# A change to a kernel

A Trainium2 kernel in Tile. Each change is traced through the code before it is run; then its result is given, and at the end why.

## The inputs

From the reference program:

~~~python
D_MODEL = 1024
BATCH = 1
SEQ = 1024
DEPTH = 2
GRID_W = 64
CTX_LEN = 256
HEAD_DIM = 64
ATTN_HEADS = 8
ATTN_KV_HEADS = 2
ATTN_GROUP = ATTN_HEADS // ATTN_KV_HEADS
ATTN_WIDTH = ATTN_HEADS * HEAD_DIM
KV_WIDTH = ATTN_KV_HEADS * HEAD_DIM
ATTN_SCALE = HEAD_DIM ** -0.5
Q_BLOCK = 128
ROPE_THETA = 10000.0
HYENA_WIDTH = 256
HYENA_ORDER = 2
SHORT_CONV = 3
FILTER_BANDS = 16
FILTER_EMB = 1 + 2 * FILTER_BANDS
FILTER_HIDDEN = 64
HYENA_TARGET = 1e-2
HYENA_FAST_DECAY_PCT = 0.3
HYENA_SLOW_DECAY_PCT = 1.5
HYENA_MIN_DECAY = math.log(HYENA_TARGET) / HYENA_SLOW_DECAY_PCT
HYENA_MAX_DECAY = math.log(HYENA_TARGET) / HYENA_FAST_DECAY_PCT
GLA_HEADS = 4
GLA_DK = 32
GLA_DV = 64
GLA_K_WIDTH = GLA_HEADS * GLA_DK
GLA_V_WIDTH = GLA_HEADS * GLA_DV
GLA_GATE_RANK = 16
GLA_GATE_TAU = 16.0
GLA_CHUNK = 64
MIX_WIDTH = ATTN_WIDTH + HYENA_WIDTH + GLA_V_WIDTH
FFN_HIDDEN = -(-8 * D_MODEL // (3 * 256)) * 256
N_MOD = 6
NORM_EPS = 1e-6
IN_WIDTH = sum(IN_SPLITS)
~~~

The reference program's inputs, by name, type and shape:

~~~text
x: float32 [1, 1024, 1024]
c: float32 [1, 1024]
ctx: float32 [1, 256, 1024]
c_ctx: float32 [1024]
ada_w: float32 [2, 1024, 6144]
ada_b: float32 [2, 6144]
norm1_g: float32 [2, 1024]
w_in: float32 [2, 1024, 2336]
q_norm_g: float32 [2, 64]
k_norm_g: float32 [2, 64]
hy_conv_w: float32 [2, 3, 768]
hy_conv_b: float32 [2, 768]
filt_w1: float32 [2, 33, 64]
filt_b1: float32 [2, 64]
filt_w2: float32 [2, 64, 64]
filt_b2: float32 [2, 64]
filt_w3: float32 [2, 64, 1024]
filt_freq: float32 [2, 64]
hy_bias: float32 [2, 2, 256]
gla_gate_w: float32 [2, 2, 16, 128]
gla_gate_b: float32 [2, 2, 128]
out_norm_g: float32 [2, 1024]
w_out: float32 [2, 1024, 1024]
norm2_g: float32 [2, 1024]
ffn_w1: float32 [2, 1024, 2816]
ffn_w3: float32 [2, 1024, 2816]
ffn_w2: float32 [2, 2816, 1024]
final_norm_g: float32 [1024]
~~~

## The kernel

This version passes the check below. Parts that the changes do not touch are left out, as marked.

~~~python
import math
from contextlib import ExitStack
import numpy as np
import concourse.bass as bass
import concourse.tile as tile
from concourse import mybir
F32 = mybir.dt.float32
F32R = mybir.dt.float32r
BF16 = mybir.dt.bfloat16
U32 = mybir.dt.uint32
AF = mybir.ActivationFunctionType
ALU = mybir.AluOpType
AX = mybir.AxisListType
P = 128
D = 1024
KC = D // P
NLAT, NCTX = 1024, 256
NTOK = NLAT + NCTX
BLK = [(0, 512), (512, 512), (1024, 256)]
DEPTH = 2
HID = 2816
NHC = HID // P
EPS = 1e-6
TWO_PI = 2.0 * math.pi
MAGIC = 1.5 * 2.0 ** 23
C_Q, C_K, C_V, C_HY, C_GQ, C_GK, C_GV, C_GR, C_GF = 0, 512, 640, 768, 1536, 1664, 1792, 2048, 2304
R_ADAB, R_N1, R_N2, R_CW, R_CB, R_HB, R_GB, R_ON, R_END = 0, 48, 56, 64, 82, 88, 92, 94, 102
def _round12(a):
    b = np.asarray(a, np.float32).view(np.uint32).astype(np.uint64)
    b = (b + 0x7FF + ((b >> 12) & 1)) & ~np.uint64(0xFFF)
    return b.astype(np.uint32).view(np.float32)
def _hilo(m):
    m = np.asarray(m, np.float64)
    hi = _round12(m.astype(np.float32))
    lo = _round12((m - hi).astype(np.float32))
    return hi, lo
def _pk(m):
    t, k = m.shape
    return np.stack([x.reshape(t // P, P, k).transpose(1, 0, 2).reshape(P, -1) for x in _hilo(m)])
# ... lines 40 to 55 left out
    def half(L):
        k, s = np.arange(L // 2), np.arange(L // 2)
        return np.cos(np.pi * (2 * k[None] + 1) * (2 * s[:, None] + 1) / (2 * L))
# ... lines 59 to 88 left out
OFF = {}
# ... lines 90 to 93 left out
DFT_W = _o
HYB = {1024: 6, 512: 4, 256: 8, "my": 6, "spec": 3, "t": 2}
class Builder:
    def __init__(self, tc, A, out, dbg=None):
        self.tc, self.nc, self.A, self.out = tc, tc.nc, A, out
        self.dbg = dbg or {}
        self.uid = 0
        self.epoch, self.sines = None, []
    def nm(self, s):
        self.uid += 1
        return f"{s}_{self.uid}"
    def dump(self, name, ap):
        if name in self.dbg:
            self.nc.sync.dma_start(out=self.dbg[name], in_=ap)
    def pool(self, name, bufs=1, **kw):
        return self.tc.tile_pool(name=self.nm(name), bufs=bufs, **kw)
    def t(self, pool, shape, dt, tag, bufs=None):
        kw = {} if bufs is None else {"bufs": bufs}
        return pool.tile(shape, dt, name=self.nm(tag), tag=tag, **kw)
    def ps(self, role=None):
        role = self.role if role is None else role
        if role is None:
            role = self.cyc[self.nps % len(self.cyc)]
            self.nps += 1
        banks = self.banks[role]
        self.turn[role] = (self.turn[role] + 1) % len(banks)
        return self.psum.tile([P, 512], F32, name=self.nm("ps"), tag=f"ps{banks[self.turn[role]]}", bufs=1)
    def roles(self, *banks):
        self.banks, self.turn = banks, [-1] * len(banks)
    def act_table(self, name):
        if self.epoch is not None:
            self.epoch.__exit__(None, None, None)
        ins = self.nc.scalar.preload_act_table_set(name)
        self.tc.keep_in_program_order(ins)
        for i in self.sines:
            self.tc.add_manual_dep(ins.ins, i.ins.name,
                                   mybir.DependencyInfo(mybir.DependencyClass.NoSync, mybir.DependencyReason.DATA), reason="sine")
        self.sines = []
        self.epoch = self.tc.issue_after(getattr(ins, "ins", ins))
        self.epoch.__enter__()
    def mm(self, out, w, x, start, stop):
        self.nc.tensor.matmul(out, w, x, start=start, stop=stop)
    def mm3(self, out, w, x, start, stop):
        self.mm(out, w[0], x[0], start, False)
        self.mm(out, w[0], x[1], False, False)
        self.mm(out, w[1], x[0], False, stop)
    def tr(self, out, in_, n=P):
        self.nc.tensor.transpose(out, in_, self.ident[:n, :n])
    def lo(self, eng, out, x, hi):
        eng.tensor_tensor(out=out, in0=x, in1=hi.bitcast(F32), op=ALU.subtract)
    def rsqrt(self, pool, v, n, tag, eps=None, bufs=2):
        nc = self.nc
        r = self.t(pool, [P, 512], F32, tag, bufs)[:, :n]
        w = self.t(pool, [P, 512], F32, tag, bufs)[:, :n]
        if eps is None:
# ... lines 149 to 151 left out
        nc.scalar.activation(r, r, AF.Exp, scale=-0.5)
# ... lines 153 to 156 left out
    def setup(self, es):
        nc, tc, A = self.nc, self.tc, self.A
        self.role, self.nps, self.cyc = None, 0, (0, 1, 2, 3)
        self.roles((0, 1), (2, 3), (4, 5), (6, 7))
        self.psum = es.enter_context(tc.tile_pool(name="psum", bufs=8, space=bass.MemoryType.PSUM))
        self.const = es.enter_context(tc.tile_pool(name="const", bufs=1, side="right"))
        self.dram = es.enter_context(tc.tile_pool(name="dram", bufs=1, space=bass.MemoryType.DRAM))
# ... lines 164 to 181 left out
        self.mod = [self.t(cp, [P, 48, 2], F32, f"mod{l}") for l in range(DEPTH)]
# ... lines 183 to 185 left out
        self.gk_d = self.t(d, [2, P, NTOK], F32, "gk_d")
        self.gv_d = self.t(d, [P, 10, 256], F32, "gv_d")
        self.gqk_d = self.t(d, [2, P, NTOK], F32, "gqk_d")
        self.gr_d = self.t(d, [2, P, NTOK], F32, "gr_d")
        self.v_d = self.t(d, [P, 10, P], F32, "v_d")
        self.qT_d = self.t(d, [4, P, NTOK], F32, "qT_d")
        self.kT_d = self.t(d, [P, NTOK], F32, "kT_d")
        self.y_d = self.t(d, [8, P, NTOK], F32, "y_d")
        self.h_d = self.t(d, [8, P, NTOK], F32, "h_d")
        self.sp_d = [self.t(d, [2, 2, P, 18, P], F32, f"sp_d{l}") for l in range(DEPTH)]
        self.spc_d = self.t(d, [2, 2, P, 6, P], F32, "spc_d")
        self.f2_d = self.t(d, [2, 64, NTOK], F32, "f2_d")
    def vectors(self, vp, silb, ahead):
        nc, A = self.nc, self.A
        for srcs in ((("c", None, 8), ("c_ctx", None, 8)),
                     (("filt_b1", None, 1), ("filt_b2", None, 1), ("filt_freq", None, 1),
                      ("hy_conv_w", R_CW, 18), ("hy_conv_b", R_CB, 6), ("hy_bias", R_HB, 4), ("gla_gate_b", R_GB, 2),
                      ("out_norm_g", R_ON, 8), ("final_norm_g", None, 8)),
                     (("ada_b", R_ADAB, 48), ("norm1_g", R_N1, 8), ("norm2_g", R_N2, 8))):
# ... lines 205 to 229 left out
    def ada_bias(self, l, part, c0, n):
        r = R_ADAB + part * 8 + c0 // P
        m = part * 8 + c0 // P
        return self.mod[l][:, m:m + n, :], self.vec[l][:, r:r + n].unsqueeze(2).to_broadcast([P, n, 2])
    def ada_raw(self, l, part, k, wp):
        raw = self.t(wp, [P, D], F32, "ada", 6)
        self.ada_last = self.nc.sync.dma_start(out=raw, in_=self.A["ada_w"][l, k * P:(k + 1) * P, part * D:(part + 1) * D])
        return raw
    def ada_pe(self, l, part, wp, silb, ahead=()):
        nc = self.nc
        ps = [self.ps(), self.ps()]
# ... lines 241 to 246 left out
        for i in range(2):
# ... lines 248 to 256 left out
            nc.vector.tensor_tensor(out=out, in0=sums, in1=bias, op=ALU.add)
    def ada_dve(self, l, part, half, wp):
        nc = self.nc
        acc = [self.t(wp, [P, 512], F32, "acc", 2) for w in range(2)]
# ... lines 261 to 270 left out
        def finish():
            ps = self.ps()
            for w in range(2):
                self.mm(ps[64 * w:64 * w + 64], self.ones[:, :64], acc[w], True, True)
            rows = self.t(wp, [P, 512], F32, "nacc", 1)[:65]
            nc.scalar.copy(rows, ps[:65])
            ps = self.ps()[:, :4 * 65].rearrange("p (m r) -> p m r", m=4)
            for m in range(4):
                self.tr(ps[:, m], rows[:, m * P:(m + 1) * P], 65)
            out, bias = self.ada_bias(l, part, c0, 4)
            nc.vector.tensor_tensor(out=out, in0=ps[:, :, 0:65:64], in1=bias, op=ALU.add)
        return finish
    def norm_scale(self, l, which):
        nc = self.nc
        sc = self.mod[l][:, (1 if which == 1 else 4) * 8:(1 if which == 1 else 4) * 8 + 8, :]
        g = self.vec[l][:, (R_N1 if which == 1 else R_N2):(R_N1 if which == 1 else R_N2) + 8]
        a = self.t(self.const, [P, 8, 2], F32, f"nsc{l}{which}")
        nc.vector.tensor_scalar(out=a, in0=sc, scalar1=-0.5, scalar2=-0.5, op0=ALU.mult, op1=ALU.add)
        nc.vector.tensor_tensor(out=a, in0=a, in1=g.unsqueeze(2).to_broadcast([P, 8, 2]), op=ALU.mult)
        return a
    def square(self, h, k, n, tp, acc):
        nc = self.nc
        if k == 0:
            acc = self.t(tp, [P, 512], F32, "nacc", 1)[:, :n]
            nc.scalar.activation(acc, h[:, k, :], AF.Square)
            return acc
        sq = self.t(tp, [P, 512], F32, "nsq", 2)[:, :n]
        nc.scalar.activation(sq, h[:, k, :], AF.Square)
        nc.vector.tensor_tensor(out=acc, in0=acc, in1=sq, op=ALU.add)
        if k < KC - 1:
            return acc
        m = n // P
        ps = self.ps(1)[:, :m]
        for j in range(m):
            self.mm(ps[:, j:j + 1], acc[:, j * P:(j + 1) * P], self.onesd[:, 0:1], True, True)
        return self.inv_rms(ps, m, tp)
    def inv_rms(self, ps, m, tp):
        nc = self.nc
        r = self.t(tp, [P, 4], F32, "nrs", 3)[:, :m]
        nc.vector.tensor_scalar(out=r, in0=ps, scalar1=EPS, scalar2=None, op0=ALU.add)
        nc.gpsimd.tensor_tensor(out=r, in0=r, in1=self.mh[:, :m], op=ALU.pow)
        return r
    def spread(self, r, n, tp):
        dg = self.t(tp, [P, 4, P], F32, "nsq", 2)[:, :n // P]
        for j in range(n // P):
            self.nc.vector.tensor_scalar(out=dg[:, j], in0=self.ident, scalar1=r[:, j:j + 1], scalar2=-2.0, op0=ALU.mult, op1=ALU.mult)
        ps = self.ps(1)[:, :n]
        self.mm(ps, self.ones, dg.rearrange("p j t -> p (j t)"), True, True)
        return ps
    def norm_u(self, h, u, scale, shift, r, tp, pool=(), tags=("s", "acc")):
        nc = self.nc
        n = h.shape[2]
        for k in range(KC):
# ... lines 324 to 329 left out
            else:
                nc.scalar.activation(hi, x, AF.Identity, bias=shift[:, k:k + 1])
                nc.vector.scalar_tensor_tensor(out=lo, in0=x, scalar=shift[:, k:k + 1], in1=hi.bitcast(F32),
                                               op0=ALU.add, op1=ALU.subtract)
    def load_w(self, src, n=P, wp=None, raws=None, lo_eng=None):
        nc = self.nc
        raw = self.t(raws or self.wp, [P, KC, P], F32, "raw", 1)
        nc.sync.dma_start(out=raw[:, :, :n], in_=src.rearrange("(k p) c -> p k c", p=P))
        if wp:
            hl = self.t(wp, [P, 2, KC, P], F32R, "hl", 1)
        else:
            self.nhl = 1 - self.nhl
            hl = self.hl[:, self.nhl * 2048:self.nhl * 2048 + 2048].rearrange("p (s k c) -> p s k c", s=2, k=KC)
        self.split(raw[:, :, :n], hl[:, 0, :, :n], hl[:, 1, :, :n], lo_eng)
        return hl
    def split(self, raw, hi, lo, lo_eng=None):
        self.nc.scalar.copy(hi, raw)
        self.lo(lo_eng or self.nc.gpsimd, lo, raw, hi)
    def load_h(self, hp, xp):
        nc, A = self.nc, self.A
        self.h = [self.t(hp, [P, KC, n], F32, f"h{b}") for b, (o, n) in enumerate(BLK)]
        def load(tci):
            src = A["x"][0, tci * P:(tci + 1) * P] if tci < 8 else A["ctx"][0, (tci - 8) * P:(tci - 7) * P]
            x = self.t(xp, [P, D], F32, "x", 4)
            nc.sync.dma_start(out=x, in_=src)
            return x
# ... lines 356 to 380 left out
    def sin_arg(self, pool, ps, b, fr, n):
# ... lines 382 to 392 left out
        return o
    def filter_mlp(self, fp, up):
        nc, A = self.nc, self.A
        w1 = self.t(fp, [33, P], F32, "fw1")
        w2 = self.t(fp, [P, P], F32, "fw2")
# ... lines 398 to 406 left out
        for o, m in BLK:
# ... lines 408 to 413 left out
            nc.sync.dma_start(out=self.f2_d.rearrange("l p t -> (l p) t")[:, o:o + m], in_=h2)
    def load_dft(self, hp):
        dft = self.t(hp, [P, 2, DFT_W], F32R, "dft", 1)
        for c0, c1 in ((0, OFF["n512"]), (OFF["n512"], DFT_W)):
            for s in range(2):
                self.nc.gpsimd.dma_start(out=dft[:, s, c0:c1], in_=self.A["c_dft"][s][:, c0:c1])
        return dft
    def filter_body(self, l, kinds, fp):
        nc, A = self.nc, self.A
        def pg():
            return self.t(fp, [P, 1024], F32, "pg", 4)
        X = self.t(fp, [P, NTOK], F32R, "X", 1)
# ... lines 426 to 519 left out
        spectra(*prev)
    def start(self, hp, sp, up, tp, u):
        nc = self.nc
        self.roles((0, 1), (2, 3, 4), (5,), (6, 7))
# ... lines 524 to 526 left out
        raws = []
        def ahead():
            yield next(x)
            for k in range(6):
                yield raws.append(self.ada_raw(0, 1, k, sp))
# ... lines 532 to 538 left out
        for _ in mlp:
# ... lines 540 to 556 left out
    def phase1(self, l):
        nc, A = self.nc, self.A
        last = l == DEPTH - 1
        W = A["w_in"][l]
        with ExitStack() as es:
# ... lines 562 to 565 left out
            if l == 0:
                up = es.enter_context(self.pool("u", reuse_waits="tile"))
                hp = self.hpool.__enter__()
                with self.pool("n1", reuse_waits="tile") as tp, self.pool("start") as sp:
                    self.start(hp, sp, up, tp, u)
            else:
# ... lines 572 to 578 left out
            if l:
                self.auxp.__exit__(None, None, None)
            fc = self.pool("filt", reuse_waits="tile")
            fp = fc.__enter__()
            self.roles((0, 1), (2, 3, 4), (5, 6, 7))
            self.nmy = 2
            self.filter_body(l, "l" if last else "lc", fp)
            self.cyc = (2,)
            tpc = self.pool("t1", 2, side="right", reuse_waits="tile")
            tp = tpc.__enter__()
            def fm(c0, blocks, evict, n=P, hl=None):
                hl = hl or self.load_w(W[:, c0:c0 + n], n)
                for b in blocks:
                    ps = self.ps()[:n, :BLK[b][1]]
                    for k in range(KC):
                        self.mm3(ps, (hl[:, 0, k, :n], hl[:, 1, k, :n]), (u[b][:, 0, k, :], u[b][:, 1, k, :]), k == 0, k == KC - 1)
                    evict(b, ps)
# ... lines 596 to 603 left out
                def ev(b, ps, x=x):
                    nc.scalar.copy(x[:, pos[b]:pos[b] + BLK[b][1]], ps)
# ... lines 606 to 621 left out
                def evr(b, ps, g=g, e=e):
                    o, n = BLK[b]
                    gb = g[:, o:o + n]
                    self.log_sigmoid(e[:, o:o + n], gb, ps)
                    nc.scalar.activation(gb, gb, AF.Exp)
                    nc.vector.tensor_tensor(out=gb, in0=ps, in1=gb, op=ALU.mult)
                fm(C_GR + m * P, latb, evr)
                nc.sync.dma_start(out=self.gr_d[m][:, :nl], in_=g[:, :nl])
            for i, (c, blocks, n, scale) in enumerate(((C_GQ, latb, nl, 32.0 ** -0.5), (C_GK, allb, NTOK, 1.0))):
                x = self.t(tp, [P, NTOK + 4], F32, "cx")
                def evqk(b, ps, x=x, scale=scale):
                    o, n = BLK[b]
                    nc.scalar.activation(x[:, o:o + n], ps, AF.Copy, scale=scale)
                hl = self.load_w(W[:, c:c + P], P)
                if i:
                    fc.__exit__(None, None, None)
                    self.w1 = es.enter_context(self.pool("w1", 1, reuse_waits="tile"))
                    gv = self.load_tm([W[:, C_GV:C_GV + 256], W[:, C_GF:C_GF + 32]], self.w1)
                fm(c, blocks, evqk, hl=hl)
# ... lines 641 to 643 left out
            tpc.__exit__(None, None, None)
            with self.pool("t1q", 2, reuse_waits="tile") as tp:
                with self.pool("t1g", 2, reuse_waits="tile") as tg:
                    self.gla_prep(l, last, gv, tg, u)
                self.atp = self.pool("attn", side="right", reuse_waits="tile")
                self.qkv(l, last, W, tp, u)
                ap = self.atp.__enter__()
# ... lines 651 to 659 left out
    def open_w(self):
        self.wpc = self.pool("wts", 1, reuse_waits="tile")
        self.wp = self.wpc.__enter__()
        self.hl = self.t(self.wp, [P, 2 * 2048], F32R, "hl", 1)
        self.nhl = 0
    def close_w(self):
        self.wpc.__exit__(None, None, None)
    def open_u0(self):
        self.u0p = self.pool("u0", 1, reuse_waits="tile")
        self.up0 = self.u0p.__enter__()
    def norm1(self, l, b, r, up):
        w = 0 if b < 2 else 1
        u = self.norm1_u[b] = self.t(up if b else self.up0, [P, 2, KC, BLK[b][1]], F32R, f"u{b}")
        self.norm_u(self.h[b], u, self.n1a[:, :, w], self.mod[l][:, 0:8, w], r, self.aux, (1, 3, 5, 7))
    def load_tm(self, srcs, wp=None):
        nc = self.nc
        hl, o, i = None, 0, 0
# ... lines 677 to 688 left out
    def tm(self, u, hl, n, tci):
        b, o = min(tci // 4, 2), (tci % 4) * P
        ps = self.ps()[:, :n]
        for k in range(KC):
            x = (u[b][:, 0, k, o:o + P], u[b][:, 1, k, o:o + P])
            self.mm(ps, x[0], hl[:, 0, k, :n], k == 0, False)
            self.mm(ps, x[0], hl[:, 1, k, :n], False, False)
            self.mm(ps, x[1], hl[:, 0, k, :n], False, k == KC - 1)
        return ps
    def log_sigmoid(self, e, out, ps, m=None, b=None):
        nc = self.nc
        nc.scalar.activation(e, ps, AF.Abs, bias=0.0 if b is None else b)
        nc.scalar.activation(e, e, AF.Exp, scale=-1.0)
        nc.scalar.activation(e, e, AF.Ln, bias=1.0)
        if b is None:
            nc.vector.scalar_tensor_tensor(out=out, in0=ps, scalar=0.0, in1=e, op0=ALU.min, op1=ALU.subtract)
        else:
            nc.vector.tensor_scalar(out=m, in0=ps, scalar1=b, scalar2=0.0, op0=ALU.add, op1=ALU.min)
            nc.vector.tensor_tensor(out=out, in0=m, in1=e, op=ALU.subtract)
    def gla_prep(self, l, last, gv, tp, u):
        nc, A = self.nc, self.A
        v = self.vec[l]
        hl, n = gv
# ... lines 712 to 739 left out
        for d in range(2):
# ... lines 741 to 746 left out
            G = self.t(tp, [P, NTOK], F32, "t5", 3)
# ... lines 748 to 763 left out
            E = self.t(tp, [P, NTOK], F32, "t5", 3)
# ... lines 765 to 770 left out
    def qkv(self, l, last, W, tp, u):
        nc, A = self.nc, self.A
# ... lines 773 to 807 left out
        def feature_major(xs, dst, c0):
            n = len(xs) * P
            ps = self.ps()[:, :n]
            for j, x in enumerate(xs):
                self.tr(ps[:, j * P:(j + 1) * P], x)
            f = self.t(tp, [P, 512], F32, "hf")[:, :n]
            nc.scalar.copy(f, ps)
            nc.scalar.dma_start(out=dst[:, c0 * P:c0 * P + n], in_=f)
        hl, n = self.load_tm([W[:, C_K:C_K + 256]])
        V = self.t(tp, [P, 10, P], F32, "V", 1)
# ... lines 818 to 838 left out
    def headnorm(self, tp, o, chunk, b0, n, l, v=None, gate=None, q=None):
# ... lines 840 to 867 left out
    def attn_q(self, ap, h, ops, b):
# ... lines 869 to 871 left out
        nt = n // P
        raw = self.t(self.ap0, [P, 512], F32, "qd", 3)[:, :n]
# ... lines 874 to 877 left out
        Z = self.zt[self.nz % 4]
# ... lines 879 to 889 left out
        ps = self.ps(0)[:, :n]
# ... lines 891 to 894 left out
    def attn_o(self, ap, ops, b, Q):
# ... lines 896 to 898 left out
        X = self.ps(2)[:, :n]
        k0 = 0 if b < 2 else 8
        acc = [None, None]
# ... lines 902 to 922 left out
    def attention(self, l, last, ap, np_):
# ... lines 924 to 927 left out
        def queries(i):
            if i >= len(jobs):
                return None
            kvh, pr, b = jobs[i]
            if kvh not in ops:
                ops[kvh] = self.attn_kv(ap, kvh)
            return [self.attn_q(ap, kvh * 4 + pr * 2 + j, ops[kvh], b) for j in range(2)]
        Q = queries(0)
        yield
        for i, (kvh, pr, b) in enumerate(jobs):
# ... lines 938 to 940 left out
            Q = nxt
# ... lines 942 to 952 left out
            self.headnorm(np_, ot, kvh * 2 + pr, BLK[b][0], n, l, v=e)
    def hyena(self, l, last, hp, np_, dp):
        nc = self.nc
        self.nmy = self.hyb["my"]
        def load(n, t0, hf):
            z = self.t(hp, [P, n], F32, f"sg{n}", self.hyb[n])
            nc.sync.dma_start(out=z, in_=self.hy_d[hf][:, t0:t0 + n])
            return z
# ... lines 961 to 963 left out
        def job(kind, n, t0, hf):
            z = zs.pop(0) if zs else load(n, t0, hf)
            for order in range(2):
                yield from self.hyena_conv(l, kind, n, t0, order, hf, z, dft, hp)
            for o in range(0, n, 512):
                m = min(512, n - o)
                self.headnorm(np_, z[:, o:o + m], 4 + hf, t0 + o, m, l)
        for kind, n, t0 in [("l", NLAT, 0)] + ([] if last else [("c", NCTX, NLAT)]):
            jobs = [job(kind, n, t0, hf) for hf in range(2)]
            while jobs:
                jobs = [j for j in jobs if next(j, self) is not self]
    def halves(self, s, L, tile):
        nc = self.nc
        d, c = tile(L), tile(L)
        nc.gpsimd.tensor_tensor(out=c, in0=s[:, 0:L], in1=s[:, L:2 * L], op=ALU.add)
        nc.vector.tensor_tensor(out=d, in0=s[:, 0:L], in1=s[:, L:2 * L], op=ALU.subtract)
        return d, c
    def fold(self, f, d, L, cyc):
        nc = self.nc
        h = L // 2
        a, b = d[:, 0:h], d[:, h:L]
        if cyc:
            nc.vector.tensor_tensor(out=f[:, 0:h], in0=a, in1=b[:, ::-1], op=ALU.add)
            nc.vector.tensor_tensor(out=f[:, h:L], in0=a, in1=b[:, ::-1], op=ALU.subtract)
        else:
            nc.vector.tensor_tensor(out=f[:, 0:h], in0=a, in1=b[:, ::-1], op=ALU.subtract)
            nc.vector.tensor_tensor(out=f[:, h:L], in0=a[:, ::-1], in1=b, op=ALU.add)
    def mat(self, dft, nm, i, c0, w, cols):
        o = OFF[nm] + i * w + c0
        return dft[:, 0, o:o + cols], dft[:, 1, o:o + cols]
    def groups(self, levels):
        return [[x] for x in levels[:-2]] + [levels[-2:]]
    def transform(self, group, dft, hp):
        nc = self.nc
        chunks = [(L, j, f) for L, f in group for j in range(max(L, 256) // 256)]
# ... lines 999 to 1010 left out
        for c in range(0, len(chunks), 2):
# ... lines 1012 to 1022 left out
            yield [(L, k) for L, k, f in chunks[c:c + 2]], ps
    def hyena_conv(self, l, kind, n, t0, order, hf, z, dft, hp):
        nc = self.nc
        spec = (self.sp_d[l] if kind == "l" else self.spc_d)[order, hf]
        def sig(L):
            return self.t(hp, [P, L], F32, f"sg{L}", self.hyb[L])
# ... lines 1029 to 1117 left out
    def gla(self, l, last, gp, np_):
        nc, A = self.nc, self.A
# ... lines 1120 to 1130 left out
        for d in range(2):
            order = [8, 9] + list(range(8)) if d == 0 else [9, 8] + list(range(7, -1, -1))
            S = None
            for i, c in enumerate(order):
# ... lines 1135 to 1151 left out
                S = S2
# ... lines 1153 to 1195 left out
    def phase2(self, l):
        last = l == DEPTH - 1
        with ExitStack() as es:
            ap = es.enter_context(self.pool("attn1", side="right", reuse_waits="tile"))
            npa = es.enter_context(self.pool("hna", 2, side="right", reuse_waits="tile"))
            self.role = 3
            self.hyb = HYB
            self.roles((0, 1, 2), (3, 4), (5,), (6, 7))
            with (self.pool("hn", 1, side="right", reuse_waits="tile") as np_, self.pool("dft", 1, reuse_waits="tile") as dp,
                  self.pool("hy", 1, reuse_waits="tile") as hp):
                self.hyena(l, last, hp, np_, dp)
            self.open_w()
            np_ = es.enter_context(self.pool("hng", 2, side="right", reuse_waits="tile"))
            with self.pool("gla", 1, reuse_waits="tile") as gp:
                for _ in self.gla(l, last, gp, np_):
                    pass
# ... lines 1212 to 1217 left out
        self.cyc = (0,)
    def phase34(self, l):
        nc, A = self.nc, self.A
        last = l == DEPTH - 1
        blks = [0, 1] if last else [0, 1, 2]
        self.open_u0()
        self.auxp = self.pool("aux", 1, side="right", reuse_waits="tile")
        aux = self.aux = self.auxp.__enter__()
        self.hpool = self.pool("h", 1, side="right", reuse_waits="tile")
        hp = self.hpool.__enter__()
        self.h = [self.t(hp, [P, KC, n], F32, f"h{b}") for b, (o, n) in enumerate(BLK)]
        u, r, fin, a = {}, {}, None, None
        ada = [(l, part, i) for part in (4, 3) for i in range(2)] if l == 0 else []
        def norm2(b, up):
            w, n = 0 if b < 2 else 1, BLK[b][1]
            u[b] = self.t(up, [P, 2, KC, n], F32R, f"u{b}")
            self.norm_u(self.h[b], u[b], a[:, :, w], self.mod[l][:, 24:32, w], self.spread(r[b], n, aux), aux, (1, 3, 5, 7))
        def ada_next():
            nonlocal fin
            if fin:
                fin()
            fin = self.ada_dve(*ada.pop(0), aux) if ada else None
        ys = {}
        def mixed(b, yp, yr):
            o, n = BLK[b]
            for k in range(KC):
                raw = self.t(yr, [P, 512], F32, "yr", 4)[:, :n]
                ld = nc.sync.dma_start(out=raw, in_=self.y_d[k][:, o:o + n])
                y = self.t(yp, [P, 2, n], F32R, f"y{b}", 8)
                self.split(raw, y[:, 0], y[:, 1], nc.vector)
                ys[b, k] = y
            with self.tc.issue_after(ld.ins):
                for k in range(KC):
                    nc.sync.dma_start(out=self.h[b][:, k, :], in_=self.h_d[k][:, o:o + n])
        with self.pool("y", reuse_waits="tile") as yr:
            mixed(0, yr, yr)
            for m in self.w_out(l, [0], ys, yr):
                if m in (1, 5):
                    ada_next()
            yc = self.pool("y1", reuse_waits="tile")
            yp = yc.__enter__()
            for b in blks[1:]:
# ... lines 1260 to 1262 left out
                    self.act_table("silu_and_others")
                if m < 3:
                    ada_next()
                if m == (0 if last else 3):
                    a = self.norm_scale(l, 2)
                    for k in range(KC):
                        r[0] = self.square(self.h[0], k, BLK[0][1], aux, r.get(0))
                    norm2(0, self.up0)
            yc.__exit__(None, None, None)
        with ExitStack() as es:
            self.upc = self.pool("u", reuse_waits="tile")
            up = self.upc.__enter__()
            if last:
                es.push(self.upc)
            wp = es.enter_context(self.pool("w4", 1, reuse_waits="tile"))
            weights = {}
            def load(m):
                c = slice(m * P, (m + 1) * P)
                ws = []
                for i, src in enumerate((A["ffn_w1"], A["ffn_w3"])):
                    j = 2 * m + i
                    ws.append(self.load_w(src[l][:, c], wp=wp if j % 3 == 2 else None, raws=wp if i else None))
                weights[m] = ws
            load(0)
            for b in blks[1:]:
                for k in range(KC):
                    r[b] = self.square(self.h[b], k, BLK[b][1], aux, r.get(b))
                norm2(b, up)
            gp = es.enter_context(self.pool("g", 2, reuse_waits="tile"))
            fp = es.enter_context(self.pool("fin", 2, reuse_waits="tile")) if last else None
            if last:
                self.fdg = self.t(fp, [P, KC, P], F32, "fdg", 1)
                for k in range(KC):
                    nc.gpsimd.tensor_scalar(out=self.fdg[:, k], in0=self.ident, scalar1=self.fng[:, k:k + 1], scalar2=0.0, op0=ALU.mult, op1=ALU.add)
            nt = NLAT if last else NTOK
            if not last:
                ada = [(l, 5, i) for i in range(2) if l == 0] + [(l + 1, p, i) for p in range(6) for i in range(2)]
            ws, w2s, gs = {}, {}, {}
            self.norm1_u, norm1 = {}, None
            def hidden(m, b):
                o, n = BLK[b]
                p1, p3 = self.ps()[:, :n], self.ps()[:, :n]
                for ps, wt in zip((p1, p3), ws[m]):
                    for k in range(KC):
                        self.mm3(ps, (wt[:, 0, k], wt[:, 1, k]), (u[b][:, 0, k], u[b][:, 1, k]), k == 0, k == KC - 1)
                s = self.t(aux, [P, 512], F32, "s", 2)[:, :n]
                nc.scalar.activation(s, p1, AF.Silu)
                nc.vector.tensor_tensor(out=s, in0=p3, in1=s, op=ALU.mult)
                nc.scalar.copy(gs[m][:, 0, o:o + n], s)
                self.lo(nc.vector, gs[m][:, 1, o:o + n], s, gs[m][:, 0, o:o + n])
            for m0 in range(0, NHC, 2):
                end = m0 == NHC - 2
                for m in range(m0, m0 + 2):
                    if m not in weights:
                        load(m)
                    ws[m] = weights.pop(m)
                    gs[m] = self.t(gp, [P, 2, nt], F32R, "g")
                    raw = self.t(wp, [P, KC, P], F32, "raw", 1)
                    nc.sync.dma_start(out=raw.rearrange("p a b -> p (a b)"), in_=A["ffn_w2"][l][m * P:(m + 1) * P, :])
                    w2s[m] = self.t(wp, [P, 2, KC, P], F32R, "w2", 2)
                    self.split(raw, w2s[m][:, 0], w2s[m][:, 1])
                    for b in blks if m < NHC - 1 else ():
                        hidden(m, b)
                    for _ in range(m + 1 if m < 2 else 0):
                        ada_next()
                if end and not last:
                    self.n1a = self.norm_scale(l + 1, 1)
                rngs = [(b, 0, BLK[b][1]) for b in blks]
                if end and last:
                    rngs = [(0, 0, 512), (1, 0, 256), (1, 256, 256)]
                    hidden(NHC - 1, 0)
                    hidden(NHC - 1, 1)
                for b, s, n in rngs:
                    o = BLK[b][0] + s
                    w, r = 0 if b < 2 else 1, None
                    if end and not last:
                        hidden(NHC - 1, b)
                        if norm1:
                            self.norm1(l + 1, *norm1, up)
                    for k in range(KC):
                        ps = self.ps()[:, :n]
                        for m in (m0, m0 + 1):
                            self.mm3(ps, (w2s[m][:, 0, k], w2s[m][:, 1, k]), (gs[m][:, 0, o:o + n], gs[m][:, 1, o:o + n]),
                                     m == m0, m > m0)
                        h = self.h[b][:, k, s:s + n]
                        nc.vector.scalar_tensor_tensor(out=h, in0=ps, scalar=self.mod[l][:, 40 + k, w:w + 1], in1=h,
                                                       op0=ALU.mult, op1=ALU.add)
                        if end:
                            r = self.square(self.h[b][:, :, s:s + n], k, n, aux, r)
                    if end and last:
                        self.finish(b, s, n, r, fp)
                    elif end:
                        norm1 = b, self.spread(r, n, aux)
                for _ in range(2 if m0 < 8 else 1):
                    ada_next()
            if norm1:
                self.norm1(l + 1, *norm1, up)
        if last:
            self.hpool.__exit__(None, None, None)
            self.auxp.__exit__(None, None, None)
            self.u0p.__exit__(None, None, None)
            self.close_w()
    def w_out(self, l, blks, ys, yp):
        nc = self.nc
        for m in range(8):
            hl = self.load_w(self.A["w_out"][l][:, m * P:(m + 1) * P], raws=yp if m % 2 else None)
            for b in blks:
                n, w = BLK[b][1], 0 if b < 2 else 1
                ps = self.ps()[:, :n]
                for k in range(KC):
                    self.mm3(ps, (hl[:, 0, k], hl[:, 1, k]), (ys[b, k][:, 0], ys[b, k][:, 1]), k == 0, k == KC - 1)
                h = self.h[b][:, m, :]
                nc.vector.scalar_tensor_tensor(out=h, in0=ps, scalar=self.mod[l][:, 16 + m, w:w + 1], in1=h,
                                               op0=ALU.mult, op1=ALU.add)
            yield m
    def finish(self, b, s, n, r, tp):
        nc = self.nc
        o = BLK[b][0] + s
        for j in range(n // P):
            ot = self.t(tp, [P, D], F32, "ot")
            for g in range(2):
                ps = self.ps()
                for k in range(4):
                    self.mm(ps[:, k * P:(k + 1) * P], self.h[b][:, 4 * g + k, s + j * P:s + (j + 1) * P], self.fdg[:, 4 * g + k], True, True)
                if g:
                    nc.vector.tensor_scalar(out=ot[:, g * 512:(g + 1) * 512], in0=ps, scalar1=r[:, j:j + 1], scalar2=None, op0=ALU.mult)
                else:
                    nc.scalar.activation(ot[:, g * 512:(g + 1) * 512], ps, AF.Copy, scale=r[:, j:j + 1])
            nc.sync.dma_start(out=self.out[0, o + j * P:o + (j + 1) * P], in_=ot)
    def build(self):
        with ExitStack() as es:
            self.act_table("silu_and_others")
            self.setup(es)
            self.hpool = self.pool("h", 1, side="right")
            for l in range(DEPTH):
                self.phase1(l)
                self.phase2(l)
                self.phase34(l)
            self.epoch.__exit__(None, None, None)
_INS = ["x", "c", "ctx", "c_ctx", "ada_w", "ada_b", "norm1_g", "w_in", "q_norm_g", "k_norm_g", "hy_conv_w", "hy_conv_b",
        "filt_w1", "filt_b1", "filt_w2", "filt_b2", "filt_w3", "filt_freq", "hy_bias", "gla_gate_w", "gla_gate_b",
        "out_norm_g", "w_out", "norm2_g", "ffn_w1", "ffn_w3", "ffn_w2", "final_norm_g"]
def kernel(**inputs):
# ... lines 1406 to 1408 left out
    arrays, A = {}, {}
    data = {n: np.ascontiguousarray(inputs[n]) for n in _INS}
    data.update({n: np.ascontiguousarray(a) for n, a in _consts().items()})
    for n, a in data.items():
        arrays[f"in_{n}"] = a
        A[n] = nc.dram_tensor(f"in_{n}", a.shape, mybir.dt.from_np(a.dtype), kind="ExternalInput").ap()
    out = nc.dram_tensor("out_0", (1, NLAT, D), F32, kind="ExternalOutput").ap()
# ... lines 1416 to 1420 left out
~~~

## The check

Each version is built for the chip and then run in the instruction-level simulator with its race detector on. The run must end, and the outputs must be finite and agree with the reference within bounds. A version can fail by a data race, a semaphore race, a deadlock, NaN or inf, wrong values, a read of memory that it has not written, or a refusal by the build. The simulator fills memory that was never written with NaN and refuses most reads of bytes that still belong to an earlier tile. Tile gives a tile its slot at its first write; tiles of one tag take their slots in the order in which the code first writes them, while other ready work may be reordered; a deadlock over slots is found when the kernel is built.

## Change 1, to the kernel above

~~~diff
--- before.py
+++ after.py
@@ -131,12 +131,12 @@
         self.sines = []
         self.epoch = self.tc.issue_after(getattr(ins, "ins", ins))
         self.epoch.__enter__()
-    def mm(self, out, w, x, start, stop):
-        self.nc.tensor.matmul(out, w, x, start=start, stop=stop)
-    def mm3(self, out, w, x, start, stop):
-        self.mm(out, w[0], x[0], start, False)
-        self.mm(out, w[0], x[1], False, False)
-        self.mm(out, w[1], x[0], False, stop)
+    def mm(self, out, w, x, start, stop, **kw):
+        self.nc.tensor.matmul(out, w, x, start=start, stop=stop, **kw)
+    def mm3(self, out, w, x, start, stop, **kw):
+        self.mm(out, w[0], x[0], start, False, **kw)
+        self.mm(out, w[0], x[1], False, False, **kw)
+        self.mm(out, w[1], x[0], False, stop, **kw)
     def tr(self, out, in_, n=P):
         self.nc.tensor.transpose(out, in_, self.ident[:n, :n])
     def lo(self, eng, out, x, hi):
@@ -192,6 +192,7 @@
         self.kT_d = self.t(d, [P, NTOK], F32, "kT_d")
         self.y_d = self.t(d, [8, P, NTOK], F32, "y_d")
         self.h_d = self.t(d, [8, P, NTOK], F32, "h_d")
+        self.g_d = self.t(d, [NHC, P, NTOK], F32, "g_d")
         self.sp_d = [self.t(d, [2, 2, P, 18, P], F32, f"sp_d{l}") for l in range(DEPTH)]
         self.spc_d = self.t(d, [2, 2, P, 6, P], F32, "spc_d")
         self.f2_d = self.t(d, [2, 64, NTOK], F32, "f2_d")
@@ -1269,77 +1270,72 @@
                         r[0] = self.square(self.h[0], k, BLK[0][1], aux, r.get(0))
                     norm2(0, self.up0)
             yc.__exit__(None, None, None)
+        nt = NLAT if last else NTOK
+        usc = self.pool("us", 1, reuse_waits="tile")
+        us = usc.__enter__()
+        B = {n: self.t(us, [P, 2, 4, 512], F32R, n) for n in ("T3", "T4", "B22", "T1", "T2")}
+        B["B11"], B["B21"] = u[0][:, :, 0:4], u[0][:, :, 4:8]
+        if not last:
+            ada = [(l, 5, i) for i in range(2)] + [(l + 1, p, i) for p in range(6) for i in range(2)]
+        for b in blks[1:]:
+            for k in range(KC):
+                r[b] = self.square(self.h[b], k, BLK[b][1], aux, r.get(b))
+            if b == 2:
+                norm2(2, us)
+            else:
+                self.norm_sums(B, a[:, :, 0], self.mod[l][:, 24:32, 0], self.spread(r[0], 512, aux), self.spread(r[1], 512, aux), aux)
+        self.hpool.__exit__(None, None, None)
+        with self.pool("up", 1, side="right", reuse_waits="tile") as wp:
+            self.up(l, B, u.get(2), wp, ada_next, 0 if last else 14)
+        usc.__exit__(None, None, None)
+        self.roles((6, 7, 0, 1, 2, 3), (4, 5))
+        self.cyc = (0,)
         with ExitStack() as es:
-            self.upc = self.pool("u", reuse_waits="tile")
-            up = self.upc.__enter__()
-            if last:
-                es.push(self.upc)
-            wp = es.enter_context(self.pool("w4", 1, reuse_waits="tile"))
-            weights = {}
-            def load(m):
-                c = slice(m * P, (m + 1) * P)
-                ws = []
-                for i, src in enumerate((A["ffn_w1"], A["ffn_w3"])):
-                    j = 2 * m + i
-                    ws.append(self.load_w(src[l][:, c], wp=wp if j % 3 == 2 else None, raws=wp if i else None))
-                weights[m] = ws
-            load(0)
-            for b in blks[1:]:
+            if not last:
+                self.upc = self.pool("u", reuse_waits="tile")
+                up = self.upc.__enter__()
+            self.hpool = self.pool("h", 1, reuse_waits="tile")
+            hp = self.hpool.__enter__()
+            self.h = [self.t(hp, [P, KC, n], F32, f"h{b}") for b, (o, n) in enumerate(BLK)]
+            for b in blks:
+                o, n = BLK[b]
                 for k in range(KC):
-                    r[b] = self.square(self.h[b], k, BLK[b][1], aux, r.get(b))
-                norm2(b, up)
-            gp = es.enter_context(self.pool("g", 2, reuse_waits="tile"))
-            fp = es.enter_context(self.pool("fin", 2, reuse_waits="tile")) if last else None
+                    nc.sync.dma_start(out=self.h[b][:, k, :], in_=self.h_d[k][:, o:o + n])
+            wp = es.enter_context(self.pool("w4", 1, side="right", reuse_waits="tile"))
+            gp = es.enter_context(self.pool("g", 2, side="right", reuse_waits="tile"))
+            fp = es.enter_context(self.pool("fin", 2, side="right", reuse_waits="tile")) if last else None
             if last:
                 self.fdg = self.t(fp, [P, KC, P], F32, "fdg", 1)
                 for k in range(KC):
                     nc.gpsimd.tensor_scalar(out=self.fdg[:, k], in0=self.ident, scalar1=self.fng[:, k:k + 1], scalar2=0.0, op0=ALU.mult, op1=ALU.add)
-            nt = NLAT if last else NTOK
-            if not last:
-                ada = [(l, 5, i) for i in range(2) if l == 0] + [(l + 1, p, i) for p in range(6) for i in range(2)]
-            ws, w2s, gs = {}, {}, {}
             self.norm1_u, norm1 = {}, None
-            def hidden(m, b):
-                o, n = BLK[b]
-                p1, p3 = self.ps()[:, :n], self.ps()[:, :n]
-                for ps, wt in zip((p1, p3), ws[m]):
-                    for k in range(KC):
-                        self.mm3(ps, (wt[:, 0, k], wt[:, 1, k]), (u[b][:, 0, k], u[b][:, 1, k]), k == 0, k == KC - 1)
-                s = self.t(aux, [P, 512], F32, "s", 2)[:, :n]
-                nc.scalar.activation(s, p1, AF.Silu)
-                nc.vector.tensor_tensor(out=s, in0=p3, in1=s, op=ALU.mult)
-                nc.scalar.copy(gs[m][:, 0, o:o + n], s)
-                self.lo(nc.vector, gs[m][:, 1, o:o + n], s, gs[m][:, 0, o:o + n])
             for m0 in range(0, NHC, 2):
                 end = m0 == NHC - 2
-                for m in range(m0, m0 + 2):
-                    if m not in weights:
-                        load(m)
-                    ws[m] = weights.pop(m)
-                    gs[m] = self.t(gp, [P, 2, nt], F32R, "g")
-                    raw = self.t(wp, [P, KC, P], F32, "raw", 1)
+                w2s, gs = {}, {}
+                for m in (m0, m0 + 1):
+                    raw = self.t((self.wp, wp)[m % 2], [P, KC, P], F32, "raw", 1)
                     nc.sync.dma_start(out=raw.rearrange("p a b -> p (a b)"), in_=A["ffn_w2"][l][m * P:(m + 1) * P, :])
-                    w2s[m] = self.t(wp, [P, 2, KC, P], F32R, "w2", 2)
+                    if m % 3 < 2:
+                        w2s[m] = self.hl[:, m % 3 * 2048:m % 3 * 2048 + 2048].rearrange("p (s k c) -> p s k c", s=2, k=KC)
+                    else:
+                        w2s[m] = self.t(wp, [P, 2, KC, P], F32R, "w2", 1)
                     self.split(raw, w2s[m][:, 0], w2s[m][:, 1])
-                    for b in blks if m < NHC - 1 else ():
-                        hidden(m, b)
-                    for _ in range(m + 1 if m < 2 else 0):
-                        ada_next()
+                    raw = self.t(gp, [P, nt], F32, "graw", 2 if last else 1)
+                    nc.sync.dma_start(out=raw, in_=self.g_d[m][:, :nt])
+                    gs[m] = self.t(gp, [P, 2, nt], F32R, "g", 3)
+                    self.split(raw, gs[m][:, 0], gs[m][:, 1])
                 if end and not last:
                     self.n1a = self.norm_scale(l + 1, 1)
                 rngs = [(b, 0, BLK[b][1]) for b in blks]
                 if end and last:
                     rngs = [(0, 0, 512), (1, 0, 256), (1, 256, 256)]
-                    hidden(NHC - 1, 0)
-                    hidden(NHC - 1, 1)
                 for b, s, n in rngs:
                     o = BLK[b][0] + s
                     w, r = 0 if b < 2 else 1, None
-                    if end and not last:
-                        hidden(NHC - 1, b)
-                        if norm1:
+                    for k in range(KC):
+                        if k == 2 and norm1:
                             self.norm1(l + 1, *norm1, up)
-                    for k in range(KC):
+                            norm1 = None
                         ps = self.ps()[:, :n]
                         for m in (m0, m0 + 1):
                             self.mm3(ps, (w2s[m][:, 0, k], w2s[m][:, 1, k]), (gs[m][:, 0, o:o + n], gs[m][:, 1, o:o + n]),
@@ -1353,7 +1349,7 @@
                         self.finish(b, s, n, r, fp)
                     elif end:
                         norm1 = b, self.spread(r, n, aux)
-                for _ in range(2 if m0 < 8 else 1):
+                if m0 < 8:
                     ada_next()
             if norm1:
                 self.norm1(l + 1, *norm1, up)
@@ -1362,6 +1358,131 @@
             self.auxp.__exit__(None, None, None)
             self.u0p.__exit__(None, None, None)
             self.close_w()
+    def norm_sums(self, B, scale, shift, r0, r1, tp):
+        nc = self.nc
+        def block(b, k, r):
+            x = self.t(tp, [P, 512], F32, ("s", "acc")[b], 2)
+            nc.vector.scalar_tensor_tensor(out=x, in0=self.h[b][:, k, :], scalar=scale[:, k:k + 1], in1=r, op0=ALU.mult, op1=ALU.mult)
+            nc.scalar.activation(x, x, AF.Identity, bias=shift[:, k:k + 1])
+            return x
+        def out(name, k, x, eng):
+            self.split(x, B[name][:, 0, k], B[name][:, 1, k], eng)
+        for k in range(4):
+            b12, b11 = block(1, k, r1), block(0, k, r0)
+            nc.gpsimd.tensor_tensor(out=b11, in0=b12, in1=b11, op=ALU.subtract)
+            out("T1", k, b11, nc.vector)
+            b22 = block(1, k + 4, r1)
+            nc.gpsimd.tensor_tensor(out=b12, in0=b22, in1=b12, op=ALU.subtract)
+            out("T3", k, b12, nc.gpsimd)
+            out("B22", k, b22, nc.vector)
+            b21 = block(0, k + 4, r0)
+            nc.gpsimd.tensor_tensor(out=b11, in0=b22, in1=b11, op=ALU.subtract)
+            out("T2", k, b11, nc.vector)
+            nc.gpsimd.tensor_tensor(out=b21, in0=b21, in1=b11, op=ALU.subtract)
+            out("T4", k, b21, nc.gpsimd)
+    def up(self, l, B, uc, wp, ada_next, nada):
+        nc, A = self.nc, self.A
+        self.roles((6,), (7,), (0,), (1,), (2,), (3,), (4, 5))
+        self.cyc = (6,)
+        extra = 2 if uc is not None else 5
+        nring = 0
+        def ring():
+            nonlocal nring
+            i = nring % (4 + extra)
+            nring += 1
+            if i < 4:
+                return self.hl[:, i * 1024:(i + 1) * 1024].rearrange("p (s k c) -> p s k c", s=2, k=4)
+            return self.t(wp, [P, 2, 4, P], F32R, "hs", extra)
+        def parts(a):
+            x = ring()
+            self.split(a, x[:, 0], x[:, 1])
+            return x
+        def tile(n=512, tag="c", bufs=6):
+            return self.t(wp, [P, 512], F32, tag, bufs)[:, :n]
+        def product(ps, a, b, start, more=False):
+            for k in range(4):
+                self.mm3(ps, (a[:, 0, k], a[:, 1, k]), (b[:, 0, k], b[:, 1, k]), start and k == 0, k == 3, skip_group_check=True)
+        def store(m, b, g):
+            o, n = BLK[b]
+            nc.sync.dma_start(out=self.g_d[m][:, o:o + n], in_=g)
+        def gated(m, b, x, y):
+            nc.scalar.activation(x, x, AF.Silu)
+            nc.vector.tensor_tensor(out=x, in0=x, in1=y, op=ALU.mult)
+            store(m, b, x)
+        for p in range(0, NHC, 2):
+            W = []
+            for src in (A["ffn_w1"], A["ffn_w3"]):
+                raws = []
+                for i in range(2):
+                    raw = self.t((self.wp, wp)[min(len(W) + i, 1)], [P, KC, P], F32, "raw", 3 if len(W) + i else 1)
+                    nc.sync.dma_start(out=raw, in_=src[l][:, (p + i) * P:(p + i + 1) * P].rearrange("(k p) c -> p k c", p=P))
+                    raws.append(raw)
+                W.append({"A11": raws[0][:, 0:4], "A12": raws[0][:, 4:8], "A21": raws[1][:, 0:4], "A22": raws[1][:, 4:8]})
+            def summed(w, out, x, y, op):
+                z = tile(512, "S", 4).rearrange("p (k c) -> p k c", k=4)
+                nc.vector.tensor_tensor(out=z, in0=W[w][x], in1=W[w][y], op=op)
+                W[w][out] = z
+            a, d, s1, s2, s5 = ([None, None] for _ in range(5))
+            hl = [{}, {}]
+            for w in range(2):
+                bk = self.ps(3 * w + 1)
+                hl[w]["A12"] = parts(W[w]["A12"])
+                product(bk, hl[w]["A12"], B["B21"], True)
+                hl[w]["A11"] = parts(W[w]["A11"])
+                a[w] = self.ps(3 * w)
+                product(a[w], hl[w]["A11"], B["B11"], True)
+                s1[w] = tile()
+                nc.scalar.copy(s1[w], a[w])
+                nc.vector.tensor_tensor(out=s1[w], in0=bk, in1=s1[w], op=ALU.add)
+            gated(p, 0, s1[0], s1[1])
+            def context(m, x, y):
+                if uc is None:
+                    return
+                ps = []
+                for w in range(2):
+                    ps.append(self.ps()[:, :NCTX])
+                    for k in range(KC):
+                        v = hl[w][x if k < 4 else y]
+                        self.mm3(ps[w], (v[:, 0, k % 4], v[:, 1, k % 4]), (uc[:, 0, k], uc[:, 1, k]), k == 0, k == KC - 1)
+                g = tile(NCTX)
+                nc.scalar.activation(g, ps[0], AF.Silu)
+                nc.vector.tensor_tensor(out=g, in0=ps[1], in1=g, op=ALU.mult)
+                store(m, 2, g)
+            context(p, "A11", "A12")
+            for w in range(2):
+                summed(w, "S1", "A21", "A22", ALU.add)
+                d[w] = self.ps(3 * w + 2)
+                product(d[w], parts(W[w]["S1"]), B["T1"], True)
+                s5[w] = tile()
+                nc.scalar.copy(s5[w], d[w])
+            for w in range(2):
+                summed(w, "S2", "S1", "A11", ALU.subtract)
+                product(a[w], parts(W[w]["S2"]), B["T2"], False)
+                s2[w] = tile()
+                nc.scalar.copy(s2[w], a[w])
+            for w in range(2):
+                summed(w, "S4", "A12", "S2", ALU.subtract)
+                product(d[w], parts(W[w]["S4"]), B["B22"], False)
+                nc.vector.tensor_tensor(out=s2[w], in0=d[w], in1=s2[w], op=ALU.add)
+            gated(p, 1, s2[0], s2[1])
+            for w in range(2):
+                summed(w, "S3", "A11", "A21", ALU.subtract)
+                product(a[w], parts(W[w]["S3"]), B["T3"], False)
+                nc.vector.tensor_tensor(out=s5[w], in0=a[w], in1=s5[w], op=ALU.add)
+            gated(p + 1, 1, s5[0], s5[1])
+            for w in range(2):
+                hl[w]["A22"] = parts(W[w]["A22"])
+                product(a[w], hl[w]["A22"], B["T4"], False)
+            g = tile()
+            nc.scalar.activation(g, a[0], AF.Silu)
+            nc.vector.tensor_tensor(out=g, in0=a[1], in1=g, op=ALU.mult)
+            store(p + 1, 0, g)
+            if uc is not None:
+                for w in range(2):
+                    hl[w]["A21"] = parts(W[w]["A21"])
+                context(p + 1, "A21", "A22")
+            for _ in range(2 if p < 6 else 1 if nada else 0):
+                ada_next()
     def w_out(self, l, blks, ys, yp):
         nc = self.nc
         for m in range(8):
@@ -1374,6 +1495,7 @@
                 h = self.h[b][:, m, :]
                 nc.vector.scalar_tensor_tensor(out=h, in0=ps, scalar=self.mod[l][:, 16 + m, w:w + 1], in1=h,
                                                op0=ALU.mult, op1=ALU.add)
+                nc.sync.dma_start(out=self.h_d[m][:, BLK[b][0]:BLK[b][0] + n], in_=h)
             yield m
     def finish(self, b, s, n, r, tp):
         nc = self.nc
~~~

### Trace

1. Hunks in order.
   - `mm`/`mm3` gain `**kw`, passed on to `matmul`.
   - `setup` adds the DRAM tile `g_d` [22,128,1280].
   - `phase34` opens `us` (T3, T4, B22, T1, T2, and u2), moves block 0/1 normalisation to `norm_sums`, closes `hpool`, runs `self.up`, then reopens `h` on the left side and reloads it from `h_d`.
   - The down loop reads `g_d` and uses slices of `self.hl` for w2.
   - `norm1` moves to k == 2, and the ada calls are recounted.
   - `norm_sums` and `up` are new: seven products per pair of hidden chunks.
   - `w_out` stores h to `h_d`.

2. Is the algebra right? A11/A12 are chunk p, k 0..3 and 4..7; A21/A22 are chunk p+1. B11, B21 are u[0]; B12, B22 are block 1.
   - `norm_sums` gives T1 = B12−B11, T3 = B22−B12, T2 = B22−T1, and "T4" = B21−T2.
   - S1 = A21+A22, S2 = S1−A11, S4 = A12−S2, S3 = A11−A21.
   - `a` = A11·B11, and bk+a is C11, stored (p,0). `a` += S2·T2 gives U2. `d` = S1·T1 + S4·B22, and U2+d is C12, stored (p,1). `a` += S3·T3, and with s5 = S1·T1 that is C22, stored (p+1,1). `a` += A22·(B21−T2) is C21, stored (p+1,0).
   - Expanding C21: A11B11 + S2T2 + S3T3 + A22B21 − A22T2 reduces to A21B11 + A22B21. The signs agree.

3. PSUM in `up`. `roles((6,),(7,),(0,),(1,),(2,),(3,),(4, 5))`: w=0 takes a=bank 6, bk=7, d=0; w=1 takes a=1, bk=2, d=3; `cyc = (6,)` sends context and ada to banks 4 and 5.
   - Does a later `start=False` product add? The first sets the bits of all 512 columns; the Trainium skill's PSUM page says a matmul without `first_mm` accumulates where the bit is set, and that `last_mm` has no observable effect. No other tile lives in bank 6, 1, 0 or 3 between the products, so nothing clears them.
   - Reads between products (`scalar.copy(s5[w], d[w])`, `copy(s2[w], a[w])`) are on the same tile, so Tile orders them against the next matmul. `skip_group_check=True` is handed to the builder's matmul; its definition is not printed and nothing is concluded from it.

4. Does the ring overwrite a live operand? With context, the ring holds 4 `hl` quarters plus 2 `hs`, and each p takes 16.
   - p=0: A12, A11, A12, A11 at 0..3, read by `context(p)`; S1 at 4, 5; S2 at 0, 1; S4 at 2, 3; S3 at 4, 5; A22 at 0, 1; A21 at 2, 3, read by `context(p + 1)`.
   - p=2 starts at 16 mod 6 = 4: four successive entries 4, 5, 0, 1, then S1 at 2, 3.
   - p=20 starts at 160 mod 6 = 4, as p=2 does. No value must survive six further entries; A12 is furthest, and `context` reads it before S1's parts. The last layer has 9 entries and 14 per p, with every operand consumed at once.

5. Slots of the other tags.
   - "S", 4 buffers: S1, S1, S2, S2, then S4 takes S1's slots after S2 and `parts` have read them, and S3 takes S2's after S4.
   - "c", 6 buffers: s1, s1, g, s5, s5, s2, and the seventh (s2 of w=1) can take s1[1]'s, last read in `gated`.
   - "raw": one in `self.wp`, three in `wp`; all last read before the next p's DMA.

6. Could a pending `fin` hold both "acc" slots when `norm_sums` needs them? Layer 0 has four entries and calls at m=1, 5, then m=0, 1, 2: the fifth runs the last `fin` and leaves None. In `up` there are 3×2 + 8 = 14 calls for 14 entries, and the first of four calls at `if m0 < 8` finishes the last. `norm_scale(l + 1, 1)` at m0=20 comes later, as do `norm1`'s "acc" tiles. The inside of `ada_dve` is partly left out.

7. `norm_sums` holds two spread tiles in PSUM together. That needs two banks in role 1. The last printed setting before is `roles((0, 1, 2), (3, 4), (5,), (6, 7))`, which has two; lines 1212–1217 are left out and could reset it. Its "acc" pair (b12, b22) and "s" pair (b11, b21) fit 2 buffers each; each tile's last split precedes the next k's block. r[0], r[1], r[2] fit "nrs" with 3.

8. Operand legality. `in0=bk, in1=s1[w]`, `in0=d[w], in1=s2[w]`, `in0=a[1], in1=g`, `in0=ps[1], in1=g` each have a single PSUM input on VectorE, which the skill's PSUM page permits. The GpSimd subtractions in `norm_sums` and `lo` see SBUF only.

9. Who writes what is reread? `h_d[m][:, o:o+n]` is stored after each `w_out` update for every block in `blks`, m 0..7; the reload covers the same blocks and k. In the last layer h2 is never read. `mixed` reads h_d of a block before that block's stores, and both are accesses of one Tile DRAM tile. `g_d[m][:, :nt]`: blocks 0 and 1 from `gated`/`store` for both chunks, block 2 from `context` in layer 0; in the last layer nt = 1024. All 22 rows are covered by p=0..20.

10. Space in layer 0, bytes without aux and const, which keep their tags.
   - Old peak: wts 20480 + u0 32768 + h 40960 + u 49152 + w4 28672 + g 20480 = 192512.
   - New with h open: 20480 + 32768 + 40960 + us (81920 + 16384) = 192512.
   - In `up`: 20480 + 32768 + 98304 + (S 8192, c 12288, raw 12288, hs 8192) = 192512.
   - Down: 20480 + 32768 + 49152 + 40960 + w4 12288 + g (5120 + 30720) = 191488.
   - Last layer `up`: 20480 + 32768 + 81920 + 53248 = 188416. None exceeds the old total.

11. Pool order. Right: aux, h; h closes before `up` opens. Left: wts, u0, us; us closes, then u and h open, h on top. The last layer closes h, aux, u0, wts in stack order. Layer 0's h is closed in `phase1`, lines partly left out; `if l: self.auxp.__exit__` follows them, and the old h lay above aux, so h's exit falls before `filt` is opened.

12. Down loop. m=0, 1 use `hl` halves 0 and 1; m=2 uses w2, m=3 half 0; m=20 w2, m=21 half 0: a pair never shares. "g" with 3 holds one pair and one ahead. `norm1` at k == 2 precedes block b's own `square` finish at k=7, so banks 4 and 5 suffice; u0's old tile was last read in `up`. After block 2 the trailing `if norm1:` handles it.

13. Weighing: no fault was found. The riskiest new access is the read of `h_d` into the second h tile, closed by the store `out=self.h_d[m][:, BLK[b][0]:BLK[b][0] + n], in_=h` in `w_out`. What remains open is the unprinted role setting, `phase1`'s exit of h, and the matmul keyword. The forecast is a pass.

Verdict before the run: it passes the check (chance of passing: 83 in 100).

### Result

The version passed the check. It also gave the right result on a Trainium2 chip.

## Why change 1 passed

A near version deadlocked:

~~~text
DeadlockException: Deadlock detected!
Tile raw_2320_10436 (needed by I-10437, InstDMACopy from kernel.py::1418) is waiting for a slot of tag 'raw' of pool 'wts_1128' (bufs=1); all of that tag's slots are held by raw_2318_10432.
Tile raw_2379_10888 (needed by I-10889, InstDMACopy from kernel.py::1418) is waiting for a slot of tag 'raw' of pool 'up_2317' (bufs=2); all of that tag's slots are held by raw_2319_10434, raw_2321_10438.
Tile nsq_2372_10862 (needed by I-10863, InstDMACopy from kernel.py::265) is waiting for a slot of tag 'nsq' of pool 'aux_2091' (bufs=2); all of that tag's slots are held by nsq_2370_10854, nsq_2371_10858.
[cut]
~~~

From that version to this one:

~~~diff
--- before.py
+++ after.py
@@ -1385,5 +1385,5 @@
         self.roles((6,), (7,), (0,), (1,), (2,), (3,), (4, 5))
         self.cyc = (6,)
-        extra = 3 if uc is not None else 6
+        extra = 2 if uc is not None else 5
         nring = 0
         def ring():
@@ -1398,6 +1398,6 @@
             self.split(a, x[:, 0], x[:, 1])
             return x
-        def tile(n=512):
-            return self.t(wp, [P, 512], F32, "c", 9)[:, :n]
+        def tile(n=512, tag="c", bufs=6):
+            return self.t(wp, [P, 512], F32, tag, bufs)[:, :n]
         def product(ps, a, b, start, more=False):
             for k in range(4):
@@ -1415,10 +1415,10 @@
                 raws = []
                 for i in range(2):
-                    raw = self.t((self.wp, wp)[i], [P, KC, P], F32, "raw", 1 if i == 0 else 2)
+                    raw = self.t((self.wp, wp)[min(len(W) + i, 1)], [P, KC, P], F32, "raw", 3 if len(W) + i else 1)
                     nc.sync.dma_start(out=raw, in_=src[l][:, (p + i) * P:(p + i + 1) * P].rearrange("(k p) c -> p k c", p=P))
                     raws.append(raw)
                 W.append({"A11": raws[0][:, 0:4], "A12": raws[0][:, 4:8], "A21": raws[1][:, 0:4], "A22": raws[1][:, 4:8]})
             def summed(w, out, x, y, op):
-                z = tile().rearrange("p (k c) -> p k c", k=4)
+                z = tile(512, "S", 4).rearrange("p (k c) -> p k c", k=4)
                 nc.vector.tensor_tensor(out=z, in0=W[w][x], in1=W[w][y], op=op)
                 W[w][out] = z
~~~

Each pair in `up` loads four weight chunks, and all stay live together. For w = 0, `raws[0]` supplies "A11" and "A12", and its last reader in code order is `summed(w, "S3", "A11", "A21", ALU.subtract)`. That comes after both w = 1 products of the first loop. The line that keeps this right is `(self.wp, wp)[min(len(W) + i, 1)]` with `3 if len(W) + i else 1`: one "raw" in `wts`, three in `up`, so four slots for four chunks.

The near version used `(self.wp, wp)[i]`. Both i = 0 chunks then shared the single `wts` slot. The message says so: raw_2320_10436 waits while raw_2318_10432 holds it. raw_2318 could not be released before S3 of w = 0. S3's tile used tag "c" there, behind `s1[1]`, whose data needs raw_2320. Tiles of one tag are first written in code order, so the cycle closes. The waits on raw_2379 and on nsq_2372 are likely consequences; the message does not join nsq_2372 to this pair.

The deciding rule is Tile's slot order together with the message. That deadlock gives no program, so nothing of the near version reached a chip. The present version passed, and the chip gave the right result.

The trace in hindsight. One clause of step 1: `norm2(0, self.up0)` stays where it was, and `norm_sums` normalises block 0 a second time for its sums, so only block 1 moved. Step 5 decided it: "one in `self.wp`, three in `wp`" gives four slots for the four chunks, and its recounts of "S" and "c" hold. It did not say why four are needed at once, and step 13 ranked the `h_d` reload as riskier. The totals 192512, 191488 and 188416, the ring positions and the ada counts recompute. Step 7 rested on left-out lines for the roles, as did step 3's claim that `cyc` governs `ps()`, since `self.role = 3` is set in `phase2`. Step 11 inferred the exit of h in `phase1`. The pass settles these, and the doubt over `skip_group_check`, for this build and simulator run; the correct chip output agrees.

To carry over. When a change interleaves two weight streams whose raw tiles are read again late in the body, count the tiles of each pool and tag alive up to the last such read and compare with `bufs`, since a tile whose slot is freed only by work that must itself wait for that tile, through data or tag order, deadlocks the build.
